# A change to a kernel

A Trainium2 kernel in raw Bass. Each change is traced through the code before it is run; then its result is given, and at the end why.

## The inputs

From the reference program:

~~~python
D_MODEL = 2048
BATCH = 1
SEQ = 512
DEPTH = 1
DEC_BATCH = 8
DEC_SEQ = 8
PAST_LEN = 4096
PAGE_SIZE = 128
HEAD_DIM = 128
N_Q_HEADS = 8
N_KV_HEADS = 2
ATTN_W = N_Q_HEADS * HEAD_DIM
KV_W = N_KV_HEADS * HEAD_DIM
LRU_W = D_MODEL // 2
N_LRU_BLOCKS = 8
LRU_BLOCK = LRU_W // N_LRU_BLOCKS
CONV_W = 4
LRU_C = 8.0
MIX_W = ATTN_W + LRU_W
IN_W = ATTN_W + 2 * KV_W + 2 * LRU_W
D_FF = 4 * D_MODEL
WINDOW = 128
ATTN_BLOCK = WINDOW
N_BUCKETS = 32
MAX_DISTANCE = 128
N_META = 16
EPS = 1e-6
kernel_name = "hymba_griffin_swa_sink_hybrid_step"
_drawn_inputs = setup_inputs
def setup_inputs(seed: int = 0) -> dict:
    key = jax.random.key(seed)
    ks = jax.random.split(key, 32)
    f32 = jnp.float32
    def nrm(k, shape, scale):
        return jax.random.normal(k, shape, f32) * scale
    kv_buf = min(WINDOW, PAST_LEN)
    u = jax.random.uniform(ks[15], (DEPTH, LRU_W), f32, 0.9, 0.999)
    a0 = u ** (1.0 / LRU_C)
    lru_lambda = jnp.log(a0) - jnp.log1p(-a0)
    return {
        "x_prompt": nrm(ks[0], (BATCH, SEQ, D_MODEL), 1.0),
        "x_sample": nrm(ks[1], (DEC_BATCH, DEC_SEQ, D_MODEL), 1.0),
        "cache_k_win": nrm(ks[2], (DEPTH, DEC_BATCH, kv_buf, N_KV_HEADS, HEAD_DIM), 1.0),
        "cache_v_win": nrm(ks[3], (DEPTH, DEC_BATCH, kv_buf, N_KV_HEADS, HEAD_DIM), 1.0),
        "state_conv": nrm(ks[4], (DEPTH, DEC_BATCH, CONV_W - 1, LRU_W), 1.0),
        "state_lru": nrm(ks[5], (DEPTH, DEC_BATCH, LRU_W), 0.5),
        "meta_tokens": nrm(ks[6], (N_META, D_MODEL), 1.0),
        "norm_mix_g": 1.0 + nrm(ks[7], (DEPTH, D_MODEL), 0.02),
        "w_in": nrm(ks[8], (DEPTH, D_MODEL, IN_W), D_MODEL ** -0.5),
        "conv_w": nrm(ks[9], (DEPTH, CONV_W, LRU_W), CONV_W ** -0.5),
        "conv_b": nrm(ks[10], (DEPTH, LRU_W), 0.01),
        "w_gate_a": nrm(ks[11], (DEPTH, N_LRU_BLOCKS, LRU_BLOCK, LRU_BLOCK), LRU_BLOCK ** -0.5),
        "b_gate_a": nrm(ks[12], (DEPTH, LRU_W), 0.01),
        "w_gate_x": nrm(ks[13], (DEPTH, N_LRU_BLOCKS, LRU_BLOCK, LRU_BLOCK), LRU_BLOCK ** -0.5),
        "b_gate_x": nrm(ks[14], (DEPTH, LRU_W), 0.01),
        "lru_lambda": lru_lambda,
        "attn_sinks": nrm(ks[16], (DEPTH, N_Q_HEADS), 1.0),
        "rel_bias": nrm(ks[17], (N_BUCKETS, N_Q_HEADS), 0.5),
        "attn_out_g": 1.0 + nrm(ks[18], (DEPTH, ATTN_W), 0.02),
        "rec_out_g": 1.0 + nrm(ks[19], (DEPTH, LRU_W), 0.02),
        "w_out": nrm(ks[20], (DEPTH, MIX_W, D_MODEL), MIX_W ** -0.5),
        "norm_mlp_g": 1.0 + nrm(ks[21], (DEPTH, D_MODEL), 0.02),
        "w_up": nrm(ks[22], (DEPTH, D_MODEL, D_FF), D_MODEL ** -0.5),
        "w_down": nrm(ks[23], (DEPTH, D_FF, D_MODEL), D_FF ** -0.5),
        "final_norm_g": 1.0 + nrm(ks[24], (D_MODEL,), 0.02),
    }
def setup_inputs(seed=0):
    import zlib
    import numpy as np
    out = dict(_drawn_inputs(seed))
    spreads = {}
    factors = {'b_gate_a': 24.069,
     'b_gate_x': 8.0,
     'attn_sinks': 8.0,
     'attn_out_g': 72.186,
     'rec_out_g': 68.452,
     'norm_mlp_g': 13.315,
     'final_norm_g': 22.616}
    for name, (base, spread) in spreads.items():
        noise = np.random.default_rng([zlib.crc32(name.encode()), seed]).standard_normal(out[name].shape)
        drawn = base * np.exp(spread * noise) if base else spread * noise
        out[name] = __import__('jax').numpy.asarray(drawn.astype(out[name].dtype))
    for name, factor in factors.items():
        out[name] = (out[name] * factor).astype(out[name].dtype)
    return out
~~~

## The kernel

This version passes the check below. Parts that the changes do not touch are left out, as marked.

~~~python
from contextlib import ExitStack
import numpy as np
import concourse.bass as bass
from concourse import mybir
F32 = mybir.dt.float32
F32R = mybir.dt.float32r
ALU = mybir.AluOpType
ACT = mybir.ActivationFunctionType
AX = mybir.AxisListType
P = 128
D_MODEL = 2048
SEQ = 512
META = 16
DEC_B = 8
DEC_T = 8
HEADS = 8
KV = 2
GQ = HEADS // KV
WINDOW = 128
LRU_W = 1024
NB = LRU_W // P
CONV_W = 4
HIST = CONV_W - 1
D_FF = 4 * D_MODEL
BUCKETS = 32
EPS = 1e-6
TP = META + SEQ
TS = DEC_B * DEC_T
T = TP + TS
HALF = T // 2
TA = T - META
HA = TA // 2
KT = D_MODEL // P
BANK = 512
SEQ_S = HIST + DEC_T
CONV_IN = HIST + TP + DEC_B * SEQ_S
LT = CONV_IN - HIST
LH = LT // 2
# ... lines 39 to 44 stand in the diff
SLABS_QKV = (HEADS + 2 * KV) * 2
SLABS_IN = SLABS_REC + SLABS_QKV
SLABS_OUT = KT * 2
S_OUT = SLABS_IN
SLABS = SLABS_IN + SLABS_OUT
G_OUT = 2 * NB + HEADS + 2 * KV
G_MLP = G_OUT + 2 * KT
NORM_X, NORM_ALL = (0, T), (META, TA)
NORM_HALF = [(0, HA), (HA, HA)]
SCALE = 128 ** -0.5
MASKED = -1e30
GY = 384
GYR = 16
GELU_C = float(np.sqrt(2.0 / np.pi))
GELU_K = 0.044715 ** 0.5
_COLS = [("g_mix", KT), ("conv_w", CONV_W * NB), ("conv_b", NB), ("b_a", NB), ("b_x", NB), ("lam", NB),
         ("g_att", HEADS), ("g_rec", NB), ("g_mlp", KT), ("g_fin", KT), ("sink_p", HEADS), ("sink_s", KV),
         ("h0", NB * DEC_B * HIST), ("hist", (NB + 1) * DEC_B * HIST)]
COL = {}
_at = 0
for _n, _w in _COLS:
# ... lines 66 to 71 stand in the diff
UP = D_FF // (2 * P)
DEPTH = KT // 2
DOWN = UP + DEPTH - 1
TILES2 = UP + DOWN
QSLOTS = DEPTH + 1
HW = HA
CW = 4 * HW
def window(v):
    if v < UP:
        return list(range(DEPTH))
    t = v - UP
    return list(range(max(0, t - DEPTH + 1), min(t + 1, UP)))
UP_SLOT = [8, 0, 1, 5, 2, 3, 4, 6]
EARLY = 4
TURN = 4
def quad_at(v, j):
    return UP_SLOT[j] if v < UP else (DEPTH - 1 + j) % QSLOTS
def quad_number(v, j):
    return j if v < UP else DEPTH + j
SUMMED = range(1, DEPTH + 1)
def diffs_before(n):
    return 3 * (n - sum(DEPTH + j < n for j in SUMMED))
FIN_BANKS = [(3, 1), (7, 5)]
X_OPERAND = [0, 1, 2, 5, 4, 3, 6]
SEEDED = [1, 2, 5, 6]
W_FREED = [5, 6, 7, 3]
W_AT = [0]
for _v in range(TILES2):
# ... lines 100 to 105 left out
for _v in range(TILES2):
# ... lines 107 to 109 left out
    elif _t > UP:
# ... lines 111 to 127 left out
        self.eng, self.sem, self.base, self.k = eng, sem, 0, 0
# ... lines 129 to 136 left out
def hymba_layer(nc, weights, x_t, params, consts, rel_bias, onehot, gy_mask, w_gates, cache_kt, cache_v,
# ... lines 138 to 159 left out
    blocks_at = region(6 * SLAB * 4)
    t2_at = region(SLAB * 4)
    pairs_at = region(3 * 2 * SLAB * 4)
# ... lines 163 to 169 left out
    ring_at = blocks_at + 3 * SLAB * 4
    w_raw = sb("w_raw", [RAW, SLAB], F32, ring_at)
    ring_at += RAW * SLAB * 4
    w_hi = [sb(f"w_hi{i}", [SLAB_K, P], F32R, ring_at + SLAB * 4 * o) for i, o in enumerate((2, 1, 5, 6))]
    w_lo = [sb(f"w_lo{i}", [SLAB_K, P], F32R, ring_at + SLAB * 4 * o) for i, o in enumerate((3, 4, 0, 7))]
    par = small("par", [NPAR])
# ... lines 176 to 186 left out
    blk = sb("blk", [6, SLAB], F32, blocks_at)
    w_t2 = sb("w_t2", [SLAB], F32, t2_at)
    w_pair = sb("w_pair", [3, 2, SLAB_K, P], F32R, pairs_at)
# ... lines 190 to 223 left out
    x_raw = sb("x_raw", [KT, T], F32, reg_x)
# ... lines 225 to 234 left out
    hs = sb("hs", [LT], F32, reg_x + 8 * LB)
    kv = sb("kv", [2 * KV, T], F32, reg_x + (KT - 2 * KV) * TILE)
    at = reg_x
    v_tok = sb("v_tok", [6, KV, P], F32, at)
    bias_s = sb("bias_s", [2, KV, P + TS], F32, at + 6144)
    q_s = sb("q_s", [KV, 2 * P], F32, at + 6144 + 3072)
    bias_p = sb("bias_p", [HEADS, 2 * P], F32, at + 6144 + 3072 + 2048)
    assert 19456 + 8192 <= (KT - 2 * KV) * TILE and 9 * LB <= (KT - 2 * KV) * TILE
    rec = sb("rec", [NB, T], F32, reg_h)
    q = sb("q", [HEADS, T], F32, reg_h + NB * TILE)
    ck = sb("ck", [DEC_B, KV, P], F32, reg_a)
    cv = sb("cv", [DEC_B, KV, P], F32, reg_a + 8192)
    probs = [sb("probs0", [GQ, 2 * P], F32, at + 19456), sb("probs1", [GQ, 2 * P], F32, at + 19456 + 4096),
             sb("probs2", [GQ, 2 * P], F32, reg_a + 8 * TILE)]
    probs_t = sb("probs_t", [2, GQ, P], F32, reg_a + 8 * TILE + 4096)
    assert 16384 <= 8 * TILE
    half_out = sb("half_out", [T], F32, stage_at)
    oneh = sb("oneh", [GY], F32, reg_h + NB * TILE)
    relb = sb("relb", [HEADS], F32, reg_h + NB * TILE + 4 * GY)
    gym = sb("gym", [GY], F32, reg_h + NB * TILE + 4 * GY + 32)
    gy = sb("gy", [GY], F32, reg_h + NB * TILE + 8 * GY + 32)
    ps = ctx.enter_context(nc.psum_tensor("ps", [P, 8, BANK], F32))
    def sem(name):
        return ctx.enter_context(nc.semaphore(name))
    raw_landed = [sem(f"raw_landed{i}") for i in range(RAW)]
    x_landed = [sem(f"x_landed{i}") for i in range(8)]
    h_landed = [sem(f"h_landed{i}") for i in range(4)]
    par_landed = sem("par_landed")
# ... lines 263 to 268 stand in the diff
    hi_ready = sem("hi_ready")
    lo_ready = sem("lo_ready")
    slab_used = sem("slab_used")
    group_out = sem("group_out")
    xhi_ready = sem("xhi_ready")
    xlo_ready = sem("xlo_ready")
    rec_lo_ready = sem("rec_lo_ready")
    x_squared = sem("x_squared")
    x_added = sem("x_added")
    sums_ready = sem("sums_ready")
    root_ready = sem("root_ready")
    var_ready = sem("var_ready")
    diag_ready = sem("diag_ready")
    spread_ready = sem("spread_ready")
    sp_atanh = sem("sp_atanh")
    rb_ready = sem("rb_ready")
    gy_ps_ready = sem("gy_ps_ready")
    gy_ready = sem("gy_ready")
    sp_exp = sem("sp_exp")
    sp_ready = sem("sp_ready")
    hist_ready = sem("hist_ready")
    pads_ready = sem("pads_ready")
    tap0_ready = sem("tap0_ready")
    conv_ready = sem("conv_ready")
    xr_kept = sem("xr_kept")
    gates_ready = sem("gates_ready")
    g_squared = sem("g_squared")
    g_poly = sem("g_poly")
# ... lines 297 to 358 left out
    def col(name, i=0, n=1):
        a = COL[name][0]
        return par[:, a + i:a + i + n]
    def dcol(name, i):
        return par[:, bass.ds(i + COL[name][0], 1)]
# ... lines 364 to 395 left out
        return quad_in[:, 0, :, :] if EARLY < n < DEPTH and n % 2 else diff[:, :, :]
    def quad_formed(v):
        if v == UP - 12:
            return DEPTH
        if UP <= v < 2 * UP - 1:
            return DEPTH + v - UP + 1
        return None
    def upper_formed(v):
        if v == UP - 12:
            return DEPTH
        if UP + 2 <= v < 2 * UP - 1:
            return DEPTH + v - UP + 1
        return None
    def diff_formed(v):
        if v == UP - 1:
            return DEPTH + 1
        return None if v == UP else quad_formed(v)
    def blk_wait(eng, v, b):
        eng.wait_ge(blk_landed[(4 * v + b) % 6], 16 * ((4 * v + b) // 6 + 1))
    block = ctx.enter_context(nc.Block())
    @block.sync
    def _(sp):
        def raw_load(i, slot, wait):
            if wait:
                sp.wait_ge(hi_ready, i * RAW + (slot - 1))
                sp.wait_ge(lo_ready, i * RAW + (slot - 1))
            sp.dma_start(w_raw[:, slot, :], weights_v[i, slot]).then_inc(raw_landed[slot], 16)
        weights_v = weights.rearrange("(i j) p n -> i j p n", j=RAW)
# ... lines 424 to 440 stand in the diff
        x_load(7)
        sp.dma_start(gate_w[:, :, :], w_gates[0]).then_inc(gate_landed, 16)
        with sp.Fori(2, SLABS // RAW) as i:
            for j in range(RAW):
                raw_load(i, j, True)
        def w_load(v, b):
            if v >= TILES2:
                return
            g = 4 * v + b
            if g >= 6:
                vo, bo = divmod(g - 6, 4)
                sp.wait_ge(wl_ready, 7 * vo + W_FREED[bo])
            elif g == 3:
                sp.wait_ge(hi_ready, SLABS)
                sp.wait_ge(lo_ready, SLABS)
            elif g == 5:
                sp.wait_ge(slab_used, SLABS)
            n = P * P * len(window(v))
            at = W_AT[v] + b * n
            sp.dma_start(w_block(v, b), w_mlp[at:at + n].rearrange("(p n) -> p n", p=P)).then_inc(blk_landed[g % 6], 16)
        def home_flat(v):
            return home(v).rearrange("p b n -> p (b n)")
        def store_hid(v):
            sp.wait_ge(hid_squared, v + 1)
            sp.dma_start(hid_dram[v], home_flat(v)).then_inc(home_stored[HOME[v]], 16)
        def store_sum(v):
            sp.wait_ge(evac, EV[v + 1])
            sp.dma_start(h_dram[(v - UP) % DEPTH], home_flat(v)).then_inc(home_stored[HOME[v]], 16)
# ... lines 469 to 563 left out
    def _(pe):
        def products(slot, k, buf, kk, first, last, meta=False):
            c0, width = (0, HALF) if meta else (META, HA)
            wh, wl = w_hi[slot][:, k, :], w_lo[slot][:, k, :]
            bank = AHEAD if buf is None else 2 * buf
            for part, (w, lo) in enumerate(((wh, 0), (wh, 1), (wl, 0))):
                for half in range(2):
                    ins = nc.tensor.matmul(ps[:, bank + half, 0:width], w,
                                           act_tile(lo, kk)[:, c0 + half * width:c0 + (half + 1) * width],
                                           start=first and part == 0, stop=last and part == 2)
            return ins
        def slab(s, slot, buf, k0, first, last, ready=None, meta=False):
            pe.wait_ge(hi_ready, s + 1)
            pe.wait_ge(lo_ready, s + 1)
            for k in range(SLAB_K):
                if ready is not None:
                    ready(k)
                ins = products(slot, k, buf, k0 + k, first and k == 0, last and k == SLAB_K - 1, meta)
# ... lines 582 to 590 left out
                                           start=j == 0, stop=j == len(parts) - 1)
            ins.then_inc(sums_ready, 1)
        def spread(n, width=TA, bank=5):
            pe.wait_ge(diag_ready, n + 1)
            for i, c in enumerate(range(0, width, BANK)):
                w = min(BANK, width - c)
                ins = nc.tensor.matmul(ps[:, bank + i, 0:w], ones, diag[:, c:c + w], start=True, stop=True)
            ins.then_inc(spread_ready, 1)
        def spread_half(src, bank):
            nc.tensor.matmul(ps[:, bank, 0:HW], ones, src, start=True, stop=True).then_inc(spread_ready, 1)
        def xready(k):
            pe.wait_ge(xhi_ready, k + 1)
            pe.wait_ge(xlo_ready, k + 1)
        def gates(n):
            pe.wait_ge(conv_ready, n + 1)
            pe.wait_ge(gate_landed, (n + 1) * 16)
            banks = (0, 1, 6, 7) if isinstance(n, int) and n == 0 else (4, 5, 6, 7)
            for gi in range(2):
                for half in range(2):
                    ins = nc.tensor.matmul(ps[:, banks[2 * gi + half], 0:LH], gate_w[:, gi, :],
                                           xc[:, half * LH:(half + 1) * LH], start=True, stop=True)
            ins.then_inc(gates_ready, 1)
        def x_sums():
            pe.wait_ge(con_landed, 16)
            pe.wait_ge(x_added, KT - 1)
            token_sums(acc, cols=NORM_X)
        def x_spread():
            pe.wait_ge(diag_ready, 1)
# ... lines 619 to 625 stand in the diff
                nc.tensor.matmul(ps[0:HEADS, 6, 0:GY], relb[0:BUCKETS, :], oneh[0:BUCKETS, :],
                                 start=True, stop=True).then_inc(gy_ps_ready, 1)
            for b in range(2):
                s = k // SLAB_K * 2 + b
# ... lines 630 to 635 stand in the diff
                    x_spread()
                ins = products(s, k % SLAB_K, b, k, k == 0, k == KT - 1, b == 0)
                if k % SLAB_K == SLAB_K - 1:
                    ins.then_inc(slab_used, 1)
        def gates_within(k):
            if k == SLAB_K - 1:
                gates(0)
        slab(4, 0, None, 0, True, False, ready=gates_within, meta=True)
        slab(5, 1, None, 8, False, True, meta=True)
        group(3, 6, 2, 1)
        gates(1)
        with pe.Fori(2, NB) as n:
            group(n * 2, n * 4, 0, 0, meta=True)
            group(n * 2 + 1, n * 4 + 2, 2, 1)
            gates(n)
        with pe.Fori(0, KV) as j:
            group(j * 2 + 2 * NB, j * 4 + SLABS_REC, 0, 0, meta=True)
            group(j * 2 + 2 * NB + 1, j * 4 + SLABS_REC + 2, 2, 1, meta=True)
        g0, s0 = 2 * NB + 2 * KV, SLABS_REC + 4 * KV
        pe.wait_ge(group_out, g0 - 1)
        slab(s0, 0, 0, 0, True, False)
        pe.wait_ge(rec_added, NB)
        token_sums(acc)
        pe.wait_ge(group_out, 2 * NB + 2 * KV)
        pe.wait_ge(tanh_x, NB)
        for b in range(SEQ // P):
            for g in range(KV):
                i = b * KV + g
# ... lines 664 to 773 left out
        def bank_free(v, i):
# ... lines 775 to 777 left out
            elif v >= UP and i in SEEDED:
                pe.wait_ge(seeded, 4 * (v - UP) + SEEDED.index(i) + 1)
            elif i == 0:
                pe.wait_ge(s1_ready, v)
            elif i == 2:
# ... lines 783 to 842 left out
                ins = nc.tensor.matmul(ps[:, 7, at:at + 1], src[:, c:c + P], ones[:, 0:1], start=opens and t == 0, stop=True,
                                       skip_group_check=True)
            return ins
        pe.wait_ge(fin_squared, 8)
        column_sums(fin_last[:, 0, :], 0, True)
        pe.wait_ge(fin_summed, 1)
        column_sums(fin_sum[:, 0, :], 0)
        column_sums(fin_sum[:, 1, :], 1)
        pe.wait_ge(fin_squared, 9)
        column_sums(fin_last[:, 2, :], 1)
        pe.wait_ge(fin_squared, 10)
        column_sums(fin_last[:, 3, :], 1)
        pe.wait_ge(fin_squared, 11)
        column_sums(fin_last[:, 1, :], 0).then_inc(sums_ready, 1)
        for half in (1, 0):
            pe.wait_ge(diag_ready, 6 - half)
            for bank in FIN_BANKS[half]:
                spread_half(fin_diag[:, half, :], bank)
    @block.scalar
    def _(act):
        def w_high(s, slot, free=True):
            act.wait_ge(raw_landed[slot % RAW], s * 8 + (16 - 8 * (slot % RAW)))
            if free:
                act.wait_ge(slab_used, s - (RING - 1))
            nc.scalar.activation(w_hi[slot][:, :, :], w_raw[:, slot % RAW, :].rearrange("p (k n) -> p k n", k=SLAB_K),
                                 ACT.Copy).then_inc(hi_ready, 1)
        def root(n, blocks=5, at=nrm):
            act.wait_ge(var_ready, n + 1)
# ... lines 871 to 877 stand in the diff
        def square_x(k):
            if k >= 3:
# ... lines 880 to 886 stand in the diff
            if k == KT - 1:
                square_x(k)
# ... lines 889 to 897 stand in the diff
        act.wait_ge(gy_ready, 1)
        act.dma_start(gy_dram.ap(), gy[0:HEADS, :].rearrange("h (o y) -> h o y", o=1).to_broadcast([HEADS, GYR, GY]))\
            .then_inc(gy_stored, 16)
        def tap0(n):
            act.wait_ge(group_out, n * 2 + 1)
            act.wait_ge(hist_ready, n + 1)
            nc.scalar.activation(xc[:, :], xp[:, 0:LT], ACT.Identity, bias=dcol("conv_b", n),
                                 scale=dcol("conv_w", n)).then_inc(tap0_ready, 1)
        def square_rec(n):
            act.wait_ge(rec_ready, n + 1)
            if not isinstance(n, int):
                act.wait_ge(rec_added, n)
            nc.scalar.activation(sq[:, 0, META:T], live_at(rec_f, n), ACT.Square).then_inc(rec_squared, 1)
        def gelu_and_gates(n):
            act.wait_ge(group_out, n * 2 + 2)
            nc.scalar.activation(gel_t[:, :], gel[:, :], ACT.Square, scale=GELU_K).then_inc(g_squared, 1)
            act.wait_ge(g_poly, n + 1)
            nc.scalar.activation(gel_t[:, :], gel_t[:, :], ACT.Tanh, scale=GELU_C).then_inc(g_tanh, 1)
        def gates(n):
            act.wait_ge(gates_ready, n + 1)
            a_ps, x_ps = ps[:, 4:6, 0:LH], ps[:, 6:8, 0:LH]
            if isinstance(n, int):
                act.wait_ge(sp_ready, 1)
                a_ps = ps[:, 0:2, 0:LH]
            nc.scalar.activation(t_a[:, :].rearrange("p (h n) -> p h n", h=2), a_ps, ACT.Tanh,
                                 bias=half_b[:, 0, bass.ds(n, 1)], scale=0.5).then_inc(tanh_a, 1)
            nc.scalar.activation(t_x[:, :].rearrange("p (h n) -> p h n", h=2), x_ps, ACT.Tanh,
                                 bias=half_b[:, 1, bass.ds(n, 1)], scale=0.5).then_inc(tanh_x, 1)
# ... lines 926 to 930 left out
        def rec_block(n):
            def high(i):
                w_high(n * 4 + i, i % RING)
# ... lines 934 to 955 left out
        for i in range(8):
            w_high(SLABS_REC + 4 + i, i % RING)
# ... lines 958 to 972 left out
        nc.scalar.activation(v_tok[:, 1:5, :, :].rearrange("p b g d -> p (b g d)").rearrange("p (c n) -> p c n", c=2),
                             ps[:, 4:6, :], ACT.Copy).then_inc(v_copied, 1)
        nc.scalar.activation(v_tok[0:META, 0, :, :], ps[0:META, 6, 0:KV * P].rearrange("p (g d) -> p g d", g=KV),
                             ACT.Copy).then_inc(v_copied, 1)
        nc.scalar.activation(v_tok[0:TS, 5, :, :], ps[0:TS, 7, 0:KV * P].rearrange("p (g d) -> p g d", g=KV),
                             ACT.Copy).then_inc(v_copied, 1)
# ... lines 979 to 981 left out
        with act.Fori(SLABS_REC // 4 + KV, SLABS_IN // 4 - 1) as j:
            for i in range(4):
                w_high(j * 4 + 4 + i, i)
# ... lines 985 to 1000 left out
        def pt_copy(u):
# ... lines 1002 to 1005 left out
            if kind == "prompt" and i > 0:
                nc.scalar.activation(probs_t[:, :, :, :], ps[:, 0:2, :].rearrange("p c (h n) -> p c h n", h=GQ),
                                     ACT.Copy).then_inc(pt_copied, 1)
            elif kind == "prompt":
                nc.scalar.activation(probs_t[0:META, 0, :, :], ps[0:META, 0, :].rearrange("p (h n) -> p h n", h=GQ),
                                     ACT.Copy).then_inc(act_step, 1)
                nc.scalar.activation(probs_t[:, 1, :, :], ps[:, 1, :].rearrange("p (h n) -> p h n", h=GQ),
                                     ACT.Copy).then_inc(pt_copied, 1)
            else:
                nc.scalar.activation(probs_t[:, 0, 0, :], ps[:, 0, 0:P], ACT.Copy).then_inc(act_step, 1)
                nc.scalar.activation(probs_t[0:TS, 1, 0, :], ps[0:TS, 1, 0:P], ACT.Copy).then_inc(pt_copied, 1)
        def out(u):
            kind, i, g = UNITS[u]
            act.wait_ge(o_ready, u + 1)
            if kind == "prompt":
                nc.scalar.activation(q[:, g * GQ:(g + 1) * GQ, META + i * P:META + (i + 1) * P],
                              ps[:, 2 + u % 2, 0:GQ * P].rearrange("p (h n) -> p h n", h=GQ), ACT.Copy).then_inc(o_copied, 1)
            else:
                c0 = TP + 32 * i
                nc.scalar.activation(q[:, g * GQ:(g + 1) * GQ, c0:c0 + 32].rearrange("p h (b t) -> p b h t", b=4),
                              ps[:, 2 + u % 2, 0:P].rearrange("p (b h t) -> p b h t", b=4, h=GQ), ACT.Copy).then_inc(o_copied, 1)
        w_high(SLABS_IN, 0)
        w_high(SLABS_IN + 1, 1)
        exps(0)
        w_high(SLABS_IN + 2, 2)
        exps(1)
        w_high(SLABS_IN + 3, 3)
# ... lines 1033 to 1035 left out
        for u in range(NU + 1):
            if 2 <= u < NU:
                exps(u)
            if u < NB:
                nc.scalar.activation(act_tile(0, 8 + u)[:, META:T], rec[:, u, META:T], ACT.Copy).then_inc(xhi_ready, 1)
# ... lines 1041 to 1051 left out
        x_v = x_t.rearrange("(k p) t -> p k t", p=P)
        for i in range(4):
            act.dma_start(h_res[:, 4 * i:4 * i + 4, :], x_v[:, 4 * i:4 * i + 4, META:T]).then_inc(h_landed[i], 16)
        act.wait_ge(o_copied, NU)
        for k in range(HEADS):
            nc.scalar.activation(act_tile(0, k)[:, META:T], q[:, k, META:T], ACT.Copy, scale=col("g_att", k)).then_inc(xhi_ready, 1)
# ... lines 1058 to 1071 left out
        def gain_h(n):
# ... lines 1073 to 1075 left out
            nc.scalar.activation(quad_src(n)[:, 0:4:3, :], halves(h_tile(2 * n)), ACT.Copy,
                                 scale=col("g_mlp", 2 * n)).then_inc(u_ready, 1)
            nc.scalar.activation(quad_src(n)[:, 1:3, :], halves(h_tile(2 * n + 1)), ACT.Copy,
                                 scale=col("g_mlp", 2 * n + 1)).then_inc(u_ready, 1)
        def gain_a21(n):
            if n == DEPTH - 1:
                act.wait_ge(diff_ready, 3 * EARLY + 1)
            nc.scalar.activation(part[:, (n - EARLY) % 3, :], h_tile(2 * n)[:, HW:TA], ACT.Copy, scale=col("g_mlp", 2 * n))\
                .then_inc(a21_ready, 1)
        def gain_psum(n):
            act.wait_ge(quad_lo, n)
            act.wait_ge(diff_ready, 3 * n)
            nc.scalar.activation(ps[:, 4, 0:HW], h_tile(2 * n)[:, 0:HW], ACT.Copy, scale=col("g_mlp", 2 * n))\
                .then_inc(u_ready, 1)
            nc.scalar.activation(ps[:, 5:7, 0:HW], halves(h_tile(2 * n + 1)), ACT.Copy, scale=col("g_mlp", 2 * n + 1))\
                .then_inc(u_ready, 1)
        def quad_high(n):
# ... lines 1093 to 1099 left out
            elif n < DEPTH:
# ... lines 1101 to 1107 left out
            else:
# ... lines 1109 to 1111 left out
                elif n <= DEPTH + 2:
# ... lines 1113 to 1115 left out
            if EARLY <= n < DEPTH:
                nc.scalar.activation(quad[:, quad_slot(n), 0, 0, :], h_tile(2 * n)[:, 0:HW], ACT.Copy,
                                     scale=col("g_mlp", 2 * n))
                nc.scalar.activation(quad[:, quad_slot(n), 0, 1:3, :], halves(h_tile(2 * n + 1)), ACT.Copy,
                                     scale=col("g_mlp", 2 * n + 1)).then_inc(quad_hi, 1)
                return
            nc.scalar.activation(quad[:, quad_slot(n), 0, 0:3, :], quad_src(n)[:, 0:3, :], ACT.Copy).then_inc(quad_hi, 1)
        def diff_high(n):
# ... lines 1124 to 1127 left out
            nc.scalar.activation(quad[:, quad_slot(n), 0, 3:7, :], diff_buf(n), ACT.Copy).then_inc(diff_hi, 1)
        def w_round(v, i):
# ... lines 1130 to 1140 left out
            nc.scalar.activation(w_half(v, i, 0), w_operand(v, i), ACT.Copy).then_inc(wh_ready, 1)
        def seed(v, i):
# ... lines 1143 to 1149 left out
            nc.scalar.activation(ps[:, i, 0:HW], home(v)[:, {1: 0, 2: 3, 5: 2, 6: 1}[i], :], ACT.Copy,
                                 scale=1.0 if i in (1, 2) else -1.0).then_inc(seeded, 1)
        def unit(v):
# ... lines 1153 to 1157 left out
            nc.scalar.activation(part[:, 0, :], ps[:, 0, 0:HW], ACT.Copy).then_inc(s1_ready, 1)
# ... lines 1159 to 1173 left out
            nc.scalar.activation(part[:, 1, :], ps[:, 2, 0:HW], ACT.Copy).then_inc(p4_ready, 1)
# ... lines 1175 to 1194 left out
        for b in range(3):
            w_high(S_OUT + 4 + b, b)
        square_h(0, 0)
        w_high(S_OUT + 7, 3)
# ... lines 1199 to 1203 left out
        with act.Fori(1, KT // 2 - TURN // 2) as j:
            for b in range(2):
                w_high(j * 4 + S_OUT + 4 + 2 * b, 2 * b)
                w_high(j * 4 + S_OUT + 5 + 2 * b, 2 * b + 1)
# ... lines 1208 to 1211 left out
        for i in range(SLABS_OUT - TURN, SLABS_OUT):
            w_high(S_OUT + i, i % RING)
# ... lines 1214 to 1252 left out
        def gain_fin(f):
# ... lines 1254 to 1256 left out
            nc.scalar.activation(home(v)[:, 0:4:3, :], home(v)[:, 0:4:3, :], ACT.Copy, scale=col("g_fin", 2 * p))\
                .then_inc(fin_scaled, 1)
            nc.scalar.activation(home(v)[:, 1:3, :], home(v)[:, 1:3, :], ACT.Copy, scale=col("g_fin", 2 * p + 1))\
                .then_inc(fin_scaled, 1)
        for v in range(TILES2):
            unit(v)
        gain_fin(4)
        gain_fin(5)
        v = TILES2 - 1
        for b, at in ((0, 1), (2, 5), (3, 6), (1, 7)):
            act.wait_ge(evac, EV[v] + at)
            nc.scalar.activation(fin_last[:, b, :], home(v)[:, b, :], ACT.Square).then_inc(fin_squared, 1)
        root(4, 6, nrm_b)
        gain_fin(6)
        for half in (1, 0):
            act.wait_ge(spread_ready, 9 - 2 * half)
            nc.scalar.activation(fin_rb[:, half, :], ps[:, FIN_BANKS[half][1], 0:HW], ACT.Copy).then_inc(fin_rb_ready, 1)
    @block.gpsimd
    def _(pool):
        step = Steps(pool, pool_step)
        def w_low(s, slot, free=True):
            pool.wait_ge(raw_landed[slot % RAW], s * 8 + (16 - 8 * (slot % RAW)))
            pool.wait_ge(hi_ready, s + 1)
            if free:
                pool.wait_ge(slab_used, s - (RING - 1))
            nc.gpsimd.tensor_tensor(w_lo[slot][:, :, :], w_raw[:, slot % RAW, :].rearrange("p (k n) -> p k n", k=SLAB_K),
                                    w_hi[slot][:, :, :].bitcast(F32), ALU.subtract).then_inc(lo_ready, 1)
        g = nc.gpsimd
        def history(n):
            a = COL["hist"][0]
# ... lines 1287 to 1293 stand in the diff
        a = COL["hist"][0]
        nc.gpsimd.tensor_copy(sample(xp, S0)[:, :, 0:HIST],
                              par[:, a:a + DEC_B * HIST].rearrange("p (b t) -> p b t", b=DEC_B)).then_inc(hist_ready, 1)
        w_low(4, 0)
        w_low(5, 1)
        pool.wait_ge(sp_atanh, 1)
        for d in (15, 13, 11, 9, 7, 5, 3, 1):
            step(g.tensor_tensor(spt[:, 0, :], spt[:, 0, :], spt[:, 3, :], ALU.mult))
            step(g.tensor_scalar(spt[:, 0, :], spt[:, 0, :], 1.0 / d, None, ALU.add))
        step(g.tensor_tensor(spt[:, 0, :], spt[:, 0, :], spt[:, 1, :], ALU.mult))
        step(g.tensor_scalar(spt[:, 0, :], spt[:, 0, :], 4.0, None, ALU.mult))
        g.tensor_tensor(sp2[:, :], spt[:, 0, :], spt[:, 2, :], ALU.add).then_inc(sp_ready, 1)
        def kept(n):
            pool.wait_ge(conv_ready, n + 1)
            nc.gpsimd.tensor_copy(conv_f[:, bass.ds(n * 9 * HIST, HIST)], xp[:, TP:TP + HIST]).then_inc(pool_step, 1)
            nc.gpsimd.tensor_copy(conv_f[:, bass.ds(n * 9 * HIST + HIST, DEC_B * HIST)].rearrange("p (b t) -> p b t", b=DEC_B),
                                  sample(xp, S0)[:, :, DEC_T:SEQ_S]).then_inc(xr_kept, 1)
            pool.wait_ge(xr_kept, n + 1)
        def add_rec(n, first):
            pool.wait_ge(rec_squared, n + 1)
            if first:
                pool.wait_ge(sums_ready, 1)
                nc.gpsimd.tensor_copy(acc[:, META:T], sq[:, 0, META:T]).then_inc(rec_added, 1)
            else:
                pool.wait_ge(rec_added, n)
                nc.gpsimd.tensor_tensor(acc[:, META:T], acc[:, META:T], sq[:, 0, META:T], ALU.add).then_inc(rec_added, 1)
        def rec_block(n, first):
            if not first:
# ... lines 1322 to 1348 left out
        for u in range(NU):
            if u < NB:
                pool.wait_ge(xhi_ready, KT + u + 1)
                nc.gpsimd.tensor_tensor(act_tile(1, 8 + u)[:, META:T], rec[:, u, META:T], act_tile(0, 8 + u)[:, META:T].bitcast(F32),
                                        ALU.subtract).then_inc(rec_lo_ready, 1)
# ... lines 1354 to 1399 left out
    def _(dve):
# ... lines 1401 to 1428 left out
            v.tensor_copy(dst[:, c0:c0 + w], ps[:, bank, 0:w]).then_inc(rb_ready, 1)
            dve.wait_ge(rb_ready, n + 1)
        def rsqrt(n, features, dst, cols=NORM_ALL):
            diagonals(n, features, cols)
            spread_out(n, dst, cols)
        dve.wait_ge(par_landed, 16)
        step(v.tensor_scalar(spt[:, 2, :], col("lam", 0, NB), -1.0, None, ALU.mult))
        v.tensor_tensor(spt[:, 0, :], col("lam", 0, NB), spt[:, 2, :], ALU.min).then_inc(sp_exp, 1)
        v.tensor_scalar(half_b[:, 0, :], col("b_a", 0, NB), 0.5, None, ALU.mult).then_inc(dve_step, 1)
        v.tensor_scalar(half_b[:, 1, :], col("b_x", 0, NB), 0.5, None, ALU.mult).then_inc(dve_step, 1)
        step.k += 2
        dve.wait_ge(sp_exp, 2)
        step(v.tensor_scalar(spt[:, 3, :], spt[:, 1, :], 2.0, None, ALU.add))
        step(v.reciprocal(spt[:, 3, :], spt[:, 3, :]))
        step(v.memset(spt[:, 0, :], 1.0 / 17.0))
        step(v.tensor_scalar(spt[:, 2, :], spt[:, 2, :], 0.0, 2.0, ALU.max, ALU.mult))
        step(v.tensor_tensor(spt[:, 1, :], spt[:, 1, :], spt[:, 3, :], ALU.mult))
        v.tensor_tensor(spt[:, 3, :], spt[:, 1, :], spt[:, 1, :], ALU.mult).then_inc(sp_atanh, 1)
        def slab_low(s):
            dve.wait_ge(hi_ready, s + 1)
            v.tensor_tensor(w_lo[s][:, :, :], w_raw[:, s % RAW, :].rearrange("p (k n) -> p k n", k=SLAB_K),
                            w_hi[s][:, :, :].bitcast(F32), ALU.subtract).then_inc(lo_ready, 1)
        def x_low(k):
            dve.wait_ge(xhi_ready, k + 1)
            v.scalar_tensor_tensor(act_tile(1, k)[:, :], x_raw[:, k, :], col("g_mix", k), act_tile(0, k)[:, :].bitcast(F32),
                                   ALU.mult, ALU.subtract).then_inc(xlo_ready, 1)
        def add_x(k):
            dve.wait_ge(x_squared, k + 1)
# ... lines 1457 to 1466 stand in the diff
                x_low(k)
# ... lines 1468 to 1473 stand in the diff
        dve.wait_ge(spread_ready, 1)
        step(v.tensor_copy(rb[:, BANK:T], ps[:, 6, GY:GY + T - BANK]))
        v.tensor_copy(rb[:, 0:BANK], ps[:, 7, 0:BANK]).then_inc(rb_ready, 1)
        dve.wait_ge(rb_ready, 1)
        STEPS_REC = 18
        first_base = step.k
        def rec_block(n):
            step.loop(n * STEPS_REC + first_base)
            dve.wait_ge(slab_used, n * 4 + 2)
            dve.wait_ge(hist_ready, n + 1)
            b = AHEAD if isinstance(n, int) and n == 1 else 0
            v.tensor_tensor(xp[:, HIST:HIST + HALF], ps[:, b, 0:HALF], rb[:, 0:HALF], ALU.mult).then_inc(dve_step, 1)
            v.tensor_tensor(xp[:, HIST + HALF:HIST + TP], ps[:, b + 1, 0:TP - HALF], rb[:, HALF:TP], ALU.mult)\
                .then_inc(dve_step, 1)
            step.k += 2
            v.tensor_tensor(sample(xp, S0)[:, :, HIST:SEQ_S],
                            ps[:, b + 1, TP - HALF:HALF].rearrange("p (b t) -> p b t", b=DEC_B),
                            rb[:, TP:T].rearrange("p (b t) -> p b t", b=DEC_B), ALU.mult).then_inc(group_out, 1)
            dve.wait_ge(group_out, n * 2 + 1)
            dve.wait_ge(tap0_ready, n + 1)
            for j in range(1, CONV_W):
                ins = v.scalar_tensor_tensor(xc[:, :], xp[:, j:j + LT], dcol("conv_w", n + j * NB), xc[:, :],
                                             ALU.mult, ALU.add)
                if j < CONV_W - 1:
                    step(ins)
            ins.then_inc(conv_ready, 1)
            dve.wait_ge(slab_used, n * 4 + 4)
            v.tensor_tensor(halves(gel[:, :]), acc_pair(1), live(rb), ALU.mult).then_inc(group_out, 1)
# ... lines 1502 to 1517 left out
            step(v.tensor_copy(pads[1], par[:, bass.ds(n * (DEC_B * HIST) + COL["h0"][0], DEC_B * HIST)].rearrange(
# ... lines 1519 to 1560 left out
        def front(u):
# ... lines 1562 to 1583 left out
            v.tensor_tensor(st[:, 2, hs_], sink, st[:, 0, hs_], ALU.subtract).then_inc(negmax_ready, 1)
# ... lines 1585 to 1607 left out
        for k in range(HEADS):
            dve.wait_ge(xhi_ready, KT + NB + k + 1)
            v.scalar_tensor_tensor(act_tile(1, k)[:, META:T], q[:, k, META:T], col("g_att", k), act_tile(0, k)[:, META:T].bitcast(F32),
                                   ALU.mult, ALU.subtract).then_inc(xlo_ready, 1)
# ... lines 1612 to 1627 left out
        def quad_diff(n):
# ... lines 1629 to 1638 left out
            v.tensor_tensor(d[:, 0:2, :], a1122, a21.to_broadcast([P, 2, HW]), ALU.subtract).then_inc(diff_ready, 1)
            dve.wait_ge(diff_ready, diffs_before(n) + 1)
            v.scalar_tensor_tensor(d[:, 2, :], d[:, 1, :], -1.0, a11, ALU.mult, ALU.subtract).then_inc(diff_ready, 1)
            dve.wait_ge(diff_ready, diffs_before(n) + 2)
            v.scalar_tensor_tensor(d[:, 3, :], a12, -1.0, d[:, 2, :], ALU.mult, ALU.subtract).then_inc(diff_ready, 1)
        def quad_low(n):
            dve.wait_ge(quad_hi, n + 1)
            x = ps[:, 4:7, 0:HW] if EARLY <= n < DEPTH else quad_src(n)[:, 0:3, :]
            v.tensor_tensor(quad[:, quad_slot(n), 1, 0:3, :], x, quad[:, quad_slot(n), 0, 0:3, :].bitcast(F32), ALU.subtract)\
                .then_inc(quad_lo, 1)
        def diff_low(n):
            dve.wait_ge(diff_hi, n + 1)
            v.tensor_tensor(quad[:, quad_slot(n), 1, 3:7, :], diff_buf(n),
                            quad[:, quad_slot(n), 0, 3:7, :].bitcast(F32), ALU.subtract).then_inc(diff_lo, 1)
        def w_rest(u, i):
# ... lines 1654 to 1656 left out
            v.tensor_tensor(w_half(u, i, 1), w_operand(u, i), w_half(u, i, 0).bitcast(F32), ALU.subtract).then_inc(wl_ready, 1)
# ... lines 1658 to 1673 left out
        def hid_sums(j):
# ... lines 1675 to 1681 left out
            v.tensor_tensor(diff[:, 0:2, :], c[:, 0:3:2, :], c[:, 3:4, :].to_broadcast([P, 2, HW]), ALU.subtract)\
                .then_inc(s_summed, 1)
            dve.wait_ge(s_summed, 3 * k + 1)
            v.scalar_tensor_tensor(diff[:, 2, :], diff[:, 1, :], -1.0, c[:, 0, :], ALU.mult, ALU.subtract).then_inc(s_summed, 1)
            dve.wait_ge(s_summed, 3 * k + 2)
            v.scalar_tensor_tensor(diff[:, 3, :], c[:, 1, :], -1.0, diff[:, 2, :], ALU.mult, ALU.subtract).then_inc(s_summed, 1)
# ... lines 1688 to 1698 left out
        def unit(u):
# ... lines 1700 to 1731 left out
            v.scalar_tensor_tensor(part[:, 3, :], bank[4], -1.0, part[:, 2, :], ALU.mult, ALU.subtract).then_inc(evac, 1)
            dve.wait_ge(p4_ready, u + 1)
            v.tensor_tensor(c[:, 3, :], part[:, 1, :], bank[4], ALU.subtract).then_inc(evac, 1)
# ... lines 1735 to 1743 left out
            v.tensor_tensor(c[:, 2, :], part[:, 3, :], bank[5], ALU.subtract).then_inc(evac, 1)
            w_sum(u + 1, 1)
            w_rest(u + 1, 1)
            if EVACS[u] == 7:
                dve.wait_ge(evac, EV[u] + 5)
                v.tensor_tensor(c[:, 3, :], c[:, 3, :], c[:, 2, :], ALU.subtract).then_inc(evac, 1)
# ... lines 1750 to 1752 left out
            v.tensor_tensor(c[:, 1, :], part[:, 3, :], bank[6], ALU.subtract).then_inc(evac, 1)
# ... lines 1754 to 1878 left out
_IN = ["weights", "x_t", "params", "consts", "rel_bias", "onehot", "gy_mask", "w_gates", "cache_kt", "cache_v",
# ... lines 1880 to 1882 left out
def kernel(x_prompt, x_sample, cache_k_win, cache_v_win, state_conv, state_lru, meta_tokens, norm_mix_g, w_in, conv_w,
# ... lines 1884 to 1892 left out
    def slab_rows(t, ks, m):
        return t[ks, m].transpose(1, 0, 2).reshape(1, P, SLAB)
# ... lines 1895 to 1930 left out
    parts = {"g_mix": per_channel(norm_mix_g), "conv_w": per_channel(A(conv_w)[0]), "conv_b": per_channel(conv_b),
             "b_a": per_channel(b_gate_a), "b_x": per_channel(b_gate_x), "lam": per_channel(lru_lambda),
             "g_att": per_channel(attn_out_g), "g_rec": per_channel(rec_out_g), "g_mlp": per_channel(norm_mlp_g),
             "g_fin": per_channel(A(final_norm_g)[None]), "sink_p": np.broadcast_to(sinks, (P, HEADS)),
             "sink_s": sink_s, "h0": h0.reshape(P, -1), "hist": hist.reshape(P, -1)}
    params = c(np.concatenate([parts[n] for n, _ in _COLS], axis=1))
# ... lines 1937 to 1947 left out
    arrays = {
        "weights": weights, "x_t": x_t, "params": params, "consts": consts, "rel_bias": c(A(rel_bias)),
# ... lines 1950 to 1976 left out
~~~

## The check

Each version is built for the chip and then run in the instruction-level simulator with its race detector on. The run must end, and the outputs must be finite and agree with the reference within bounds. A version can fail by a data race, a semaphore race, a deadlock, NaN or inf, wrong values, a read of memory that it has not written, or a refusal by the build. The simulator fills memory that was never written with NaN and refuses most reads of bytes that still belong to an earlier tile.

## Change 1, to the kernel above

~~~diff
--- before.py
+++ after.py
@@ -39,6 +39,7 @@
 S0 = TP + HIST
 SLAB_K = 8
 SLAB = SLAB_K * P
+HEAD_K = SLAB_K // 2
 RING = 4
 RAW = 2
 SLABS_REC = 2 * NB * 2
@@ -66,6 +67,7 @@
     COL[_n] = (_at, _w)
     _at += _w
 NPAR = _at
+PAR_HEAD = COL["g_att"][0]
 UNITS = [("prompt", i, g) for g in range(KV) for i in range(SEQ // P)] + [("sample", i, g) for g in range(KV) for i in range(2)]
 NU = len(UNITS)
 NU_PROMPT = SEQ // P * KV
@@ -263,6 +265,10 @@
     con_landed = sem("con_landed")
     rel_landed = sem("rel_landed")
     gate_landed = sem("gate_landed")
+    head_landed = [sem("head_landed0"), sem("head_landed1")]
+    par_rest = sem("par_rest")
+    head_hi = sem("head_hi")
+    head_lo = sem("head_lo")
     cache_landed = sem("cache_landed")
     gy_stored = sem("gy_stored")
     bias_landed = sem("bias_landed")
@@ -424,17 +430,23 @@
         x_v = x_t.rearrange("(k p) t -> p k t", p=P)
         def x_load(i):
             sp.dma_start(x_raw[:, 2 * i:2 * i + 2, :], x_v[:, 2 * i:2 * i + 2, :]).then_inc(x_landed[i], 16)
-        sp.dma_start(par[:, :], params).then_inc(par_landed, 16)
-        raw_load(0, 0, False)
-        x_load(0)
+        sp.dma_start(par[:, 0:PAR_HEAD], params[:, 0:PAR_HEAD]).then_inc(par_landed, 16)
+        sp.dma_start(w_raw[:, 0, 0:HEAD_K * P], weights_v[0, 0, :, 0:HEAD_K * P]).then_inc(head_landed[0], 16)
+        sp.dma_start(x_raw[:, 0:1, :], x_v[:, 0:1, :]).then_inc(head_landed[1], 16)
+        sp.dma_start(x_raw[:, 1:2, :], x_v[:, 1:2, :]).then_inc(x_landed[0], 16)
         raw_load(0, 1, False)
-        for i in range(1, 5):
+        x_load(1)
+        sp.dma_start(w_raw[:, 0, HEAD_K * P:SLAB], weights_v[0, 0, :, HEAD_K * P:SLAB]).then_inc(raw_landed[0], 16)
+        for i in range(2, 5):
             x_load(i)
+        sp.dma_start(par[:, PAR_HEAD:NPAR], params[:, PAR_HEAD:NPAR]).then_inc(par_rest, 16)
         sp.dma_start(con[:, :, :], consts).then_inc(con_landed, 16)
         sp.dma_start(oneh[0:BUCKETS, :], onehot).then_inc(rel_landed, 16)
         sp.dma_start(relb[0:BUCKETS, :], rel_bias).then_inc(rel_landed, 16)
         sp.dma_start(gym[0:HEADS, :], gy_mask).then_inc(rel_landed, 16)
-        raw_load(1, 0, True)
+        sp.wait_ge(hi_ready, 2)
+        sp.wait_ge(lo_ready, 2)
+        raw_load(1, 0, False)
         x_load(5)
         raw_load(1, 1, True)
         x_load(6)
@@ -619,7 +631,16 @@
             nc.tensor.matmul(ps[:, 7, 0:BANK], ones, diag[:, 0:BANK], start=True, stop=True)
             pe.wait_ge(gy_ready, 1)
             nc.tensor.matmul(ps[:, 6, GY:GY + T - BANK], ones, diag[:, BANK:T], start=True, stop=True).then_inc(spread_ready, 1)
-        for k in range(KT):
+        pe.wait_ge(head_hi, 1)
+        pe.wait_ge(head_lo, 1)
+        for k in range(2):
+            xready(k)
+            products(0, k, 0, k, k == 0, False, True)
+        pe.wait_ge(hi_ready, 1)
+        pe.wait_ge(lo_ready, 1)
+        for k in range(2):
+            products(1, k, 1, k, k == 0, False)
+        for k in range(2, KT):
             xready(k)
             if k == KT - 6:
                 pe.wait_ge(rel_landed, 48)
@@ -630,6 +651,9 @@
                 if k % SLAB_K == 0:
                     pe.wait_ge(hi_ready, s + 1)
                     pe.wait_ge(lo_ready, s + 1)
+                if k == HEAD_K and b == 0:
+                    pe.wait_ge(hi_ready, 2)
+                    pe.wait_ge(lo_ready, 2)
                 if k == KT - 3 and b == 1:
                     x_sums()
                 if k == KT - 1 and b == 1:
@@ -871,7 +895,9 @@
             nc.scalar.activation(at[:, 0, 0:blocks], at[:, 1, 0:blocks], ACT.Sqrt).then_inc(root_ready, 1)
         act.wait_ge(sp_exp, 1)
         nc.scalar.activation(spt[:, 1, :], spt[:, 0, :], ACT.Exp).then_inc(sp_exp, 1)
-        w_high(0, 0, False)
+        act.wait_ge(head_landed[0], 16)
+        nc.scalar.activation(w_hi[0][:, 0:HEAD_K, :], w_raw[:, 0, 0:HEAD_K * P].rearrange("p (k n) -> p k n", k=HEAD_K),
+                             ACT.Copy).then_inc(head_hi, 1)
         def x_high(k):
             nc.scalar.activation(act_tile(0, k)[:, :], x_raw[:, k, :], ACT.Copy, scale=col("g_mix", k))\
                 .then_inc(xhi_ready, 1)
@@ -880,7 +906,9 @@
                 act.wait_ge(x_added, k - 2)
             nc.scalar.activation(acc[:, :] if k == 0 else sq[:, k % 2, :], x_raw[:, k, :], ACT.Square).then_inc(x_squared, 1)
         for k in range(KT):
-            if k % 2 == 0:
+            if k == 0:
+                act.wait_ge(head_landed[1], 16)
+            elif k % 2 == 0 or k == 1:
                 act.wait_ge(x_landed[k // 2], 16)
             if k in (6, 8):
                 w_high(k // 2 - 1, k // 2 - 1, False)
@@ -889,9 +917,17 @@
                 x_high(k)
                 continue
             x_high(k)
-            if k == 0:
+            if k == 1:
+                square_x(0)
                 w_high(1, 1, False)
-            square_x(k)
+            if k == 3:
+                act.wait_ge(raw_landed[0], 16)
+                nc.scalar.activation(w_hi[0][:, HEAD_K:, :],
+                                     w_raw[:, 0, HEAD_K * P:SLAB].rearrange("p (k n) -> p k n", k=HEAD_K),
+                                     ACT.Copy).then_inc(hi_ready, 1)
+            if k > 0:
+                square_x(k)
+        act.wait_ge(par_rest, 16)
         w_high(4, 0)
         root(0)
         w_high(5, 1)
@@ -1287,7 +1323,7 @@
             nc.gpsimd.tensor_copy(sample(xp, S0)[:, :, 0:HIST],
                                   par[:, bass.ds(n * (DEC_B * HIST) + a, DEC_B * HIST)].rearrange(
                                       "p (b t) -> p b t", b=DEC_B)).then_inc(hist_ready, 1)
-        pool.wait_ge(par_landed, 16)
+        pool.wait_ge(par_rest, 16)
         pool.wait_ge(x_squared, 2)
         pool.wait_ge(xlo_ready, 2)
         step(nc.gpsimd.memset(xp[:, 0:HIST], 0.0))
@@ -1457,10 +1493,20 @@
             if k >= 2:
                 dve.wait_ge(x_added, k - 1)
             v.tensor_tensor(acc[:, :], acc[:, :], sq[:, k % 2, :], ALU.add).then_inc(x_added, 1)
-        slab_low(0)
+        dve.wait_ge(head_hi, 1)
+        v.tensor_tensor(w_lo[0][:, 0:HEAD_K, :], w_raw[:, 0, 0:HEAD_K * P].rearrange("p (k n) -> p k n", k=HEAD_K),
+                        w_hi[0][:, 0:HEAD_K, :].bitcast(F32), ALU.subtract).then_inc(head_lo, 1)
         x_low(0)
-        slab_low(1)
-        for k in range(1, KT):
+        x_low(1)
+        dve.wait_ge(hi_ready, 1)
+        v.tensor_tensor(w_lo[1][:, :, :], w_raw[:, 1, :].rearrange("p (k n) -> p k n", k=SLAB_K),
+                        w_hi[1][:, :, :].bitcast(F32), ALU.subtract).then_inc(lo_ready, 1)
+        add_x(1)
+        for k in range(2, KT):
+            if k == 4:
+                dve.wait_ge(hi_ready, 2)
+                v.tensor_tensor(w_lo[0][:, HEAD_K:, :], w_raw[:, 0, HEAD_K * P:SLAB].rearrange("p (k n) -> p k n", k=HEAD_K),
+                                w_hi[0][:, HEAD_K:, :].bitcast(F32), ALU.subtract).then_inc(lo_ready, 1)
             if k in (7, 8):
                 slab_low(k - 5)
             if k < KT - 1:
@@ -1468,6 +1514,7 @@
                 add_x(k)
         add_x(KT - 1)
         x_low(KT - 1)
+        dve.wait_ge(par_rest, 16)
         diagonals(0, D_MODEL, NORM_X)
         dve.wait_ge(gy_ps_ready, 1)
         v.tensor_tensor(gy[0:HEADS, :], ps[0:HEADS, 6, 0:GY], gym[0:HEADS, :], ALU.add).then_inc(gy_ready, 1)
~~~

### Trace

1. Hunks in order.
- Constants: `HEAD_K = 4`; `PAR_HEAD = COL["g_att"][0]` cuts `par` after `lam`.
- New semaphores: `head_landed[0..1]`, `par_rest`, `head_hi`, `head_lo`.
- SP: `par`, slab 0 and x tiles 0/1 are each loaded in two pieces; `raw_load(1, 0)` now waits for 2 on `hi_ready` and `lo_ready`.
- PE: k = 0, 1 are peeled, with banks 0/1 first and then banks 2/3; a new wait stands at k = 4.
- ACT: slab 0 is rounded in halves, the second at k = 3; `square_x(0)` moves into trip 1; a `par_rest` wait follows the loop.
- Pool: `par_landed` becomes `par_rest`.
- DVE: slab 0's low part is made in halves; tile 1 is peeled; a `par_rest` wait precedes `diagonals`.

2. Who writes `par` before each read? The first piece holds g_mix, conv_w, conv_b, b_a, b_x and lam. DVE waits `par_landed` 16 and then reads lam, b_a and b_x. ACT's `x_high` reads g_mix after `act.wait_ge(sp_exp, 1)`, which DVE increments after its `par_landed` wait. The second piece holds g_att through hist. Pool's first read in the changed area is `par[:, a:a + DEC_B * HIST]` at hist, after `pool.wait_ge(par_rest, 16)`. DVE reads h0 in `rec_block`, after its new wait. ACT reads g_att and later columns after its own wait. Pool no longer waits on `par_landed`, but `pool.wait_ge(sp_atanh, 1)` still puts it behind DVE's wait for anything later. The two pieces meet exactly at `PAR_HEAD`, so no column is missed.

3. Slab 0's landing. Head: `w_raw[:, 0, 0:512]` increments `head_landed[0]`. Tail: 512:1024 increments `raw_landed[0]` to 16. ACT waits `head_landed[0]` before the head and `raw_landed[0]` 16 before the tail. The next load of slot 0 brings `raw_landed[0]` to 32, and `w_high(2, 2)` waits 2*8 + 16 = 32. For slot 1, `w_high(1, 1)` waits 8 + 8 = 16 and `w_high(3, 3)` waits 24 + 8 = 32. These agree, and the totals per slot are unchanged.

4. The meaning of `hi_ready` and `lo_ready` changes for the first two values. `hi_ready` 1 is now slab 1 (ACT trip 1), 2 is slab 0's tail (trip 3), 3 is slab 2 (trip 6) and 4 is slab 3 (trip 8). `lo_ready` 1 is slab 1, 2 is slab 0's tail (DVE before k = 4), 3 and 4 are `slab_low(2)` and `slab_low(3)` at k = 7, 8. Does any old user read 1 as slab 0? The old `raw_load(1, 0, True)` would have waited 2 - 1 = 1, which would now mean slab 1 only. The new lines `sp.wait_ge(hi_ready, 2)` and `sp.wait_ge(lo_ready, 2)` replace that. `raw_load(1, 1, True)` waits 2, past slab 1. `raw_load(2, 0)` waits 3, slab 2. DVE's slab 1 part waits `hi_ready` 1 explicitly instead of through `slab_low(1)`, which would have waited 2. All agree.

5. Is the head part of slot 0 free when `raw_load(1, 0)` overwrites it? Its readers are ACT's head copy and DVE's head subtract, which signal `head_hi` and `head_lo`, while SP waits only on later increments. These later increments come from the same two engines. The Trainium skill's PSUM page calls the ScalarE and VectorE queues strict FIFO, and its VectorE page says that the next op does not start until the pipe empties, though one that is not held starts earlier. Its stale-read warning concerns a consumer on the same engine with no semaphore, whereas here the later party is a DMA behind several later instructions. ACT's head read is moreover covered exactly: DVE waits `head_hi`. The DVE head read is followed by `x_low(0)`, `x_low(1)`, the slab 1 subtract, three `add_x` calls with waits on x counts, and the tail subtract. The printed kernel relies on the same kind of order, since `tap0` reads `xp[:, 0:LT]` after `group_out`, which only the third DVE write raises. No race here.

6. Two writers of `lo_ready`: can Pool's increment for slab 4 come before DVE's fourth? `w_low(4, 0)` waits `hi_ready` 5, which ACT raises after its loop, where `square_x(15)` waited `x_added` 13. DVE reaches that only after `slab_low(3)` at k = 8. The order is fixed.

7. x tiles. Tile 0 increments `head_landed[1]`; tile 1 alone brings `x_landed[0]` to 16. ACT trip 0 waits the former, trip 1 waits `x_landed[0]`, trip 2 `x_landed[1]`, trip 3 nothing because its pair landed, trip 4 `x_landed[2]`. DVE's `x_low(k)` reads `x_raw` behind `xhi_ready` k + 1. Every tile is waited for.

8. Squares. ACT trip 0: `x_high(0)` only. Trip 1: `x_high(1)`, `square_x(0)` into `acc`, `w_high(1)`, `square_x(1)` into `sq[:, 1]`. Trip 2: `square_x(2)` into `sq[:, 0]`. Trip 3: tail copy, then `square_x(3)` into `sq[:, 1]` after `x_added` 1. Trip 15 squares, then calls `x_high(15)` and continues. Each tile is squared once and in order, so `x_squared` k + 1 still means tile k. DVE: `add_x(1)` waits `x_squared` 2 and makes `x_added` 1; `add_x(2)` waits 1; the last is 15. PE's `x_sums` waits 15. Pool's `x_squared` 2 and `xlo_ready` 2 still mean that tiles 0 and 1 are finished by both engines.

9. PE. `products(0, k, 0, k, k == 0, False, True)` is slot 0, banks 0/1, meta columns, as the old b = 0 call. `products(1, k, 1, k, k == 0, False)` is banks 2/3 with meta False, as b = 1. Each bank sees `start` once, at its own k = 0, part 0, so no `first_mm` clears another open group. In the loop, k = 2, 3 use `w_hi[0]` tiles 2, 3, inside the head; k = 4, b = 0 waits 2 and 2 for the tail; k = 8 waits 3 and 4. `slab_used` is first raised at k = 7, and 1 and 2 still mean slabs 0 and 1.
Reuse of `w_hi[0]` by `w_high(4, 0)` waits `slab_used` 1; PE had waited `head_lo` and `lo_ready` 2, so DVE's reads precede it. ACT's tail write and PE's head reads touch disjoint halves of `w_hi[0]`.

10. Can the engines lock? SP issues everything through `x_load(4)`, con, oneh, relb and gym without a wait. It then waits `hi_ready` 2 (ACT trip 3) and `lo_ready` 2 (DVE before k = 4). ACT trip 3 needs tile 3, the tail and `x_added` 1. DVE before k = 4 needs `x_squared` 4, which is ACT trip 3. Tiles 0 to 3 and the tail are issued before the wait. ACT trip 4 needs `x_added` 2, already behind DVE. ACT trip 6 needs `raw_landed[0]` 32, which follows SP's wait; tile 10 (`x_load(5)`) comes next. ACT trip 8 needs `raw_load(1, 1)`, which waits 2 and 2. DVE at k = 7 waits `hi_ready` 3 from trip 6. No cycle.

11. Legality. `w_raw[:, 0, 0:512]` rearranges to 4 x 128, matching `w_hi[0][:, 0:4, :]`; the tail is likewise 4 x 128. Both VectorE SBUF inputs start at partition 0, so the quadrant hazard on the skill's VectorE page does not arise. All the DMAs copy fp32 to fp32 on SP. Five more semaphores are added; the full total cannot be formed because declarations are left out, but the growth is small.

12. Weighing. Values and accumulation order per bank are unchanged. The riskiest new access is the DMA of slab 2 over slot 0, whose head readers signal other semaphores; `sp.wait_ge(lo_ready, 2)` with in-order VectorE closes it. The remaining doubt lies in left-out lines that might use `x_landed[0]` or `par_landed`. The forecast is a pass.

Verdict before the run: it passes the check (chance of passing: 88 in 100).

### Result

The version passed the check.

## Why change 1 passed

A near version failed with a semaphore race:

~~~text
SemaphoreRace: SP (I-135) increments semaphore 114:par_landed from 16 to 32 and is not ordered after DVE (I-19569)'s wait for it >= 16, which can be met by SP (I-125) (incremented it to 16) and also by this update: on hardware the wait may pass after either.
~~~

From that version to this one:

~~~diff
--- before.py
+++ after.py
@@ -267,4 +267,5 @@
     gate_landed = sem("gate_landed")
     head_landed = [sem("head_landed0"), sem("head_landed1")]
+    par_rest = sem("par_rest")
     head_hi = sem("head_hi")
     head_lo = sem("head_lo")
@@ -439,5 +440,5 @@
         for i in range(2, 5):
             x_load(i)
-        sp.dma_start(par[:, PAR_HEAD:NPAR], params[:, PAR_HEAD:NPAR]).then_inc(par_landed, 16)
+        sp.dma_start(par[:, PAR_HEAD:NPAR], params[:, PAR_HEAD:NPAR]).then_inc(par_rest, 16)
         sp.dma_start(con[:, :, :], consts).then_inc(con_landed, 16)
         sp.dma_start(oneh[0:BUCKETS, :], onehot).then_inc(rel_landed, 16)
@@ -927,5 +928,5 @@
             if k > 0:
                 square_x(k)
-        act.wait_ge(par_landed, 32)
+        act.wait_ge(par_rest, 16)
         w_high(4, 0)
         root(0)
@@ -1323,5 +1324,5 @@
                                   par[:, bass.ds(n * (DEC_B * HIST) + a, DEC_B * HIST)].rearrange(
                                       "p (b t) -> p b t", b=DEC_B)).then_inc(hist_ready, 1)
-        pool.wait_ge(par_landed, 32)
+        pool.wait_ge(par_rest, 16)
         pool.wait_ge(x_squared, 2)
         pool.wait_ge(xlo_ready, 2)
@@ -1514,5 +1515,5 @@
         add_x(KT - 1)
         x_low(KT - 1)
-        dve.wait_ge(par_landed, 32)
+        dve.wait_ge(par_rest, 16)
         diagonals(0, D_MODEL, NORM_X)
         dve.wait_ge(gy_ps_ready, 1)
~~~

The easiest place to break was the split load of `par`. Its two pieces are two DMAs from SP, and early readers need only the first: DVE waits `dve.wait_ge(par_landed, 16)` before it reads lam, b_a and b_x.

The near version put the second piece on the same semaphore, `.then_inc(par_landed, 16)`, with later readers waiting for 32. The message names that pair: SP's increment from 16 to 32 is not ordered after DVE's wait for 16, and that wait "can be met by" either update. The rule comes from the message. The Trainium skill's DMA page gives the chip-side reason: each DMA posts its increments from up to 16 engines that finish independently, so two DMAs in flight on one semaphore can fill a count of 16 before the first has wholly landed. DVE could then read lam or b_a too early.

Here the second piece raises `par_rest`, and ACT, Pool and DVE wait `par_rest` 16 before g_att, hist and h0 are needed. `par_landed` gets one increment of 16, so its wait has one meaning. The same separation holds for slab 0's head and x tile 0, on `head_landed[0]` and `head_landed[1]`. The slab's tail alone brings `raw_landed[0]` to 16, and `raw_load(1, 0, False)` follows waits for `hi_ready` 2 and `lo_ready` 2.

The trace in hindsight. The forecast was right. Step 2 decided it by giving each piece of `par` its own semaphore and its waits; step 3 did so for slab 0, though neither stated the rule that two loads in flight together may not share a count when a reader waits for only the first.

Step 5 is right in "three `add_x` calls": before the tail subtract DVE runs `add_x(1)`, `add_x(2)` and `add_x(3)`; its list only leaves out `x_low(2)` and `x_low(3)`, which also stand there.

The order of the head readers before the DMA rests in step 5 on VectorE's in-order queue; the pass settles that for the checker only. Step 12's doubt about `x_landed[0]` and `par_landed` in left-out lines is settled likewise.

To carry over. When one load is split into two DMAs that may be in flight together, and a reader waits for only the first, check that each piece has its own semaphore and that every reader waits, itself or behind another engine's signal raised after such a wait, on the one for its bytes.
